# Gated causal softmax attention block with ALiBi, residual and RMS norms

A Trainium2 kernel in Tile, and a series of changes to it. Each change is traced through the code, then its result is given.

The kernel runs one layer over 256 rows of width 1024: RMS norm, the v, z, q and k projections, causal attention with distance slopes for 16 heads in eight pairs, a Silu gate, the output projection, the residual and a final RMS norm. Projection operands are split into a rounded F32R part and a remainder, and each product is three matmuls into one of eight PSUM banks. Every SBUF tile has its own place in a pool with `bufs=1`; weight rows and columns rotate through five `raw` tiles and five `wh`/`wl` pairs. Work is recorded with `Plan.add`, whose read and write keys create dependencies on tasks added earlier; `order` simulates the engines and emits the tasks sorted by start time. Under `tc.manual_schedule()` that emission order stands, and the tile framework derives the semaphore waits from the bytes each instruction touches.

## The reference

~~~python
import jax, jax.numpy as jnp
from jax import lax
import numpy as np
D_MODEL = 1024
BATCH = 1
SEQ = 256
DEPTH = 1
N_HEADS = 16
HEAD_DIM = D_MODEL // N_HEADS
N_MIXERS = 2
MOBA_BLOCK = 256
MOBA_TOPK = 3
MOBA_Q_CHUNK = 64
SB_Q_BLOCK = 128
NORM_EPS = 1e-6
kernel_name = "moba_stickbreaking_interleaved_hybrid"
def rms_norm(x, g):
    xf = x.astype(jnp.float32)
    y = xf * lax.rsqrt(jnp.mean(xf * xf, axis=-1, keepdims=True) + NORM_EPS)
    return (y * g.astype(jnp.float32)).astype(x.dtype)
def alibi_slopes(n_heads):
    return jnp.asarray(2.0 ** (-8.0 * np.arange(1, n_heads + 1) / n_heads), dtype=jnp.float32)
def moba_attention(q, k, v):
    b, h, s, dh = q.shape
    n_blk = -(-s // MOBA_BLOCK)
    s_pad = n_blk * MOBA_BLOCK
    pad = ((0, 0), (0, 0), (0, s_pad - s), (0, 0))
    qp, kp, vp = jnp.pad(q, pad), jnp.pad(k, pad), jnp.pad(v, pad)
    k_blk = kp.reshape(b, h, n_blk, MOBA_BLOCK, dh)
    v_blk = vp.reshape(b, h, n_blk, MOBA_BLOCK, dh)
    k_mean = jnp.mean(k_blk.astype(jnp.float32), axis=3)
    n_sel = min(MOBA_TOPK, n_blk - 1)
    n_chunks = s_pad // MOBA_Q_CHUNK
    slopes = alibi_slopes(h)
    scale = dh ** -0.5
    blk_ar = jnp.arange(MOBA_BLOCK)
    def one_chunk(idx):
        bi = idx // n_chunks
        q0 = (idx % n_chunks) * MOBA_Q_CHUNK
        qf = lax.dynamic_slice_in_dim(qp[bi], q0, MOBA_Q_CHUNK, axis=1).astype(jnp.float32)
        cur = q0 // MOBA_BLOCK
        t_pos = q0 + jnp.arange(MOBA_Q_CHUNK)
        kb, vb = k_blk[bi], v_blk[bi]
        own_k = lax.dynamic_index_in_dim(kb, cur, axis=1, keepdims=False).astype(jnp.float32)
        own_v = lax.dynamic_index_in_dim(vb, cur, axis=1, keepdims=False).astype(jnp.float32)
        s_own = cur * MOBA_BLOCK + blk_ar
        dist_own = (t_pos[:, None] - s_own[None, :]).astype(jnp.float32)
        logit_own = jnp.einsum('hqd,hkd->hqk', qf, own_k) * scale - slopes[:, None, None] * dist_own[None]
        logit_own = jnp.where((s_own[None, :] <= t_pos[:, None])[None], logit_own, -jnp.inf)
        if n_sel == 0:
            probs = jax.nn.softmax(logit_own, axis=-1)
            return jnp.einsum('hqk,hkd->hqd', probs, own_v)
        gate = jnp.einsum('hqd,hnd->hqn', qf, k_mean[bi])
        gate = jnp.where((jnp.arange(n_blk) < cur)[None, None, :], gate, -jnp.inf)
        _, sel = lax.top_k(gate, n_sel)
        sel_valid = sel < cur
        k_sel = jax.vmap(lambda kh, ih: kh[ih])(kb, sel).astype(jnp.float32)
        v_sel = jax.vmap(lambda vh, ih: vh[ih])(vb, sel).astype(jnp.float32)
        s_sel = sel[..., None] * MOBA_BLOCK + blk_ar
        dist_sel = (t_pos[None, :, None, None] - s_sel).astype(jnp.float32)
        logit_sel = jnp.einsum('hqd,hqnkd->hqnk', qf, k_sel) * scale - slopes[:, None, None, None] * dist_sel
        logit_sel = jnp.where(sel_valid[..., None], logit_sel, -jnp.inf)
        n_past = n_sel * MOBA_BLOCK
        logits = jnp.concatenate([logit_sel.reshape(h, MOBA_Q_CHUNK, n_past), logit_own], axis=-1)
        probs = jax.nn.softmax(logits, axis=-1)
        p_sel = probs[..., :n_past].reshape(h, MOBA_Q_CHUNK, n_sel, MOBA_BLOCK)
        p_own = probs[..., n_past:]
        return (jnp.einsum('hqnk,hqnkd->hqd', p_sel, v_sel)
                + jnp.einsum('hqk,hkd->hqd', p_own, own_v))
    outs = lax.map(one_chunk, jnp.arange(b * n_chunks))
    outs = outs.reshape(b, n_chunks, h, MOBA_Q_CHUNK, dh).transpose(0, 2, 1, 3, 4)
    return outs.reshape(b, h, s_pad, dh)[:, :, :s].astype(q.dtype)
def stick_breaking_attention(q, k, v):
    b, h, s, dh = q.shape
    n_qb = s // SB_Q_BLOCK
    scale = dh ** -0.5
    s_pos = jnp.arange(s)
    def one_block(idx):
        bi = idx // n_qb
        q0 = (idx % n_qb) * SB_Q_BLOCK
        qf = lax.dynamic_slice_in_dim(q[bi], q0, SB_Q_BLOCK, axis=1).astype(jnp.float32)
        z = jnp.einsum('hqd,hkd->hqk', qf, k[bi].astype(jnp.float32)) * scale
        t_pos = q0 + jnp.arange(SB_Q_BLOCK)
        strict = (s_pos[None, :] < t_pos[:, None])[None]
        log_1m_beta = jnp.where(strict, jax.nn.log_sigmoid(-z), 0.0)
        suffix = lax.cumsum(log_1m_beta, axis=2, reverse=True) - log_1m_beta
        w = jnp.where(strict, jnp.exp(jax.nn.log_sigmoid(z) + suffix), 0.0)
        return jnp.einsum('hqk,hkd->hqd', w, v[bi].astype(jnp.float32))
    outs = lax.map(one_block, jnp.arange(b * n_qb))
    outs = outs.reshape(b, n_qb, h, SB_Q_BLOCK, dh).transpose(0, 2, 1, 3, 4)
    return outs.reshape(b, h, s, dh).astype(q.dtype)
def mixer_branch(hn, w_in, w_out, mixer_id):
    b, s, d = hn.shape
    proj = jnp.einsum('bsd,de->bse', hn, w_in)
    q, k, v, z = jnp.split(proj, 4, axis=-1)
    to_heads = lambda t: t.reshape(b, s, N_HEADS, HEAD_DIM).transpose(0, 2, 1, 3)
    if mixer_id == 0:
        o = moba_attention(to_heads(q), to_heads(k), to_heads(v))
    else:
        o = stick_breaking_attention(to_heads(q), to_heads(k), to_heads(v))
    o = o.transpose(0, 2, 1, 3).reshape(b, s, d)
    return jnp.einsum('bse,ed->bsd', o * jax.nn.silu(z), w_out)
def setup_inputs(seed: int = 0) -> dict:
    key = jax.random.key(seed)
    k_x, k_g, k_in, k_out, k_f = jax.random.split(key, 5)
    x = jax.random.normal(k_x, (BATCH, SEQ, D_MODEL), jnp.float32)
    norm_g = 1.0 + 0.02 * jax.random.normal(k_g, (DEPTH, D_MODEL), jnp.float32)
    w_in = jax.random.normal(k_in, (DEPTH, D_MODEL, 4 * D_MODEL), jnp.float32) * D_MODEL ** -0.5
    w_out = jax.random.normal(k_out, (DEPTH, D_MODEL, D_MODEL), jnp.float32) * D_MODEL ** -0.5
    final_g = 1.0 + 0.02 * jax.random.normal(k_f, (D_MODEL,), jnp.float32)
    return {"x": x, "norm_g": norm_g, "w_in": w_in, "w_out": w_out, "final_g": final_g}
def reference(x, norm_g, w_in, w_out, final_g):
    h = x
    for i in range(DEPTH):
        h = h + mixer_branch(rms_norm(h, norm_g[i]), w_in[i], w_out[i], i % N_MIXERS)
    return rms_norm(h, final_g)
_drawn_inputs = setup_inputs
def setup_inputs(seed=0):
    import zlib
    import numpy as np
    out = dict(_drawn_inputs(seed))
    spreads = {}
    factors = {'norm_g': 6.975, 'final_g': 2.877}
    for name, (base, spread) in spreads.items():
        noise = np.random.default_rng([zlib.crc32(name.encode()), seed]).standard_normal(out[name].shape)
        drawn = base * np.exp(spread * noise) if base else spread * noise
        out[name] = __import__('jax').numpy.asarray(drawn.astype(out[name].dtype))
    for name, factor in factors.items():
        out[name] = (out[name] * factor).astype(out[name].dtype)
    return out
~~~

## The kernel

This version passes the check below.

~~~python
from contextlib import ExitStack
import concourse.bass as bass
import concourse.tile as tile
from concourse import mybir
from concourse._compat import with_exitstack
from concourse.masks import make_identity
F32 = mybir.dt.float32
F32R = mybir.dt.float32r
BF16 = mybir.dt.bfloat16
AF = mybir.ActivationFunctionType
OP = mybir.AluOpType
S = 256
D = 1024
H = 16
DH = 64
P = 128
ND = D // P
NS = S // P
NP = H // 2
EPS = 1e-6
MASKED = 3.0e38
HALF = (slice(0, DH), slice(DH, P))
BLK = ((slice(0, 128), slice(128, 256)), (slice(128, 384), slice(0, 256)))
class Plan:
    def __init__(self):
        self.tasks = []
        self.last = {}
    def add(self, engine, cost, due, fn, reads=(), writes=(), lat=0.12, slack=0.0):
        n = len(self.tasks)
        deps = set()
        for r in reads:
            w, rs = self.last.setdefault(r, (None, []))
            if w is not None:
                deps.add(w)
            rs.append(n)
        for r in writes:
            w, rs = self.last.get(r, (None, []))
            deps.update(rs)
            if w is not None:
                deps.add(w)
            self.last[r] = (n, [])
        deps.discard(n)
        self.tasks.append((engine, cost, due, fn, deps, lat, slack))
        return n
    def order(self):
        n = len(self.tasks)
        left = [len(t[4]) for t in self.tasks]
        users = [[] for _ in range(n)]
        for i, t in enumerate(self.tasks):
            for d in t[4]:
                users[d].append(i)
        ready = [0.0] * n
        open_ = {}
        for i, t in enumerate(self.tasks):
            open_.setdefault(t[0], [])
            if not left[i]:
                open_[t[0]].append(i)
        free = dict.fromkeys(open_, 0.0)
        wire = 5.4
        out = []
        for _ in range(n):
            best = None
            for e, c in open_.items():
                if not c:
                    continue
                t0 = max(free[e], min(ready[i] for i in c))
                i = min((i for i in c if ready[i] <= t0), key=lambda i: (self.tasks[i][2], i))
                if best is None or (t0, i) < best:
                    best = (t0, i)
            t0, i = best
            e, cost, due, fn, deps, lat, slack = self.tasks[i]
            open_[e].remove(i)
            if e == "SP":
                free[e] = t0 + 0.43
                wire = end = max(wire, t0 + 1.9) + cost
            else:
                free[e] = end = t0 + cost
            out.append((t0, i))
            for u in users[i]:
                ready[u] = max(ready[u], end + lat + self.tasks[u][6])
                left[u] -= 1
                if not left[u]:
                    open_[self.tasks[u][0]].append(u)
        self.starts = sorted(out)
        return [self.tasks[i][3] for _, i in self.starts]
@with_exitstack
def hybrid_trunk(ctx: ExitStack, tc: tile.TileContext, x, norm_g, w_in, w_out, final_g, out):
    nc = tc.nc
    x2 = x.rearrange("b s d -> (b s) d")
    out2 = out.rearrange("b s d -> (b s) d")
    wi = w_in[0].rearrange("(t p) e -> p t e", p=P)
    wo = w_out[0].rearrange("(t p) e -> p t e", p=P)
    one = ctx.enter_context(tc.tile_pool(name="one", bufs=1))
    ps = ctx.enter_context(tc.tile_pool(name="ps", bufs=1, space=bass.MemoryType.PSUM))
    ctx.enter_context(tc.manual_schedule())
    def sb(name, shape, dtype=F32):
        return one.tile(shape, dtype, name=name)
    xs = [sb(f"xs{j}", [P, D]) for j in range(NS)]
    gr, gT = sb("gr", [ND, P]), sb("gT", [P, ND])
    warm, tabl = sb("warm", [P, 256], BF16), sb("tabl", [P, 1])
    ident, mhalf = sb("ident", [P, P]), sb("mhalf", [P, 2])
    dist, bias = sb("dist", [P, S]), sb("bias", [P, H, S])
    zs = sb("zs", [P, ND, S])
    sb("pad0", [P, 24])
    gh, gl = sb("gh", [P, ND, S], F32R), sb("gl", [P, ND, S], F32R)
    sb("pad1", [P, 16])
    nh, nlo = sb("nh", [P, ND, S], F32R), sb("nlo", [P, ND, S], F32R)
    rbc, v, fg = sb("rbc", [P, S]), sb("v", [P, NS, D]), sb("fg", [P, D])
    ss, ms, rstd = sb("ss", [P, NS]), sb("ms", [P, NS]), sb("rstd", [P, NS])
    NRAW, NSPL = 5, 5
    raw = [sb(f"raw{i}", [P, 2 * D]) for i in range(NRAW)]
    sb("pad2", [P, 24])
    wh = [sb(f"wh{i}", [P, D], F32R) for i in range(NSPL)]
    wl = [sb(f"wl{i}", [P, D], F32R) for i in range(NSPL)]
    NQ = 2
    qq = [sb(f"qq{i}", [P, 2, S], F32R) for i in range(NQ)]
    sb("pad3", [P, 16])
    kk = [sb(f"kk{i}", [P, 2, S], F32R) for i in range(NQ)]
    kl = [sb(f"kl{i}", [P, 2, S], F32R) for i in range(NQ)]
    NN = 3
    nl = [sb(f"nl{i}", [P, 2, 384]) for i in range(NN)]
    st = [sb(f"st{i}", [P, 3, 2, 2]) for i in range(NN)]
    pT = [sb(f"pT{i}", [P, 2, 384]) for i in range(2)]
    gt = [sb(f"gt{i}", [P, S]) for i in range(2)]
    sq, rf = sb("sq", [P, NS, 3]), sb("rf", [P, NS])
    bank = [ps.tile([P, 512], F32, name=f"bank{i}") for i in range(8)]
    nc.sync.dma_start(xs[0][:, :256], x2[0:P, :256])
    nc.scalar.dma_start(gr, norm_g[0].rearrange("(t p) -> t p", p=P))
    nc.scalar.dma_start(xs[1][:, :256], x2[P:, :256])
    for i in range(2):
        a = slice(i * 512, i * 512 + 512)
        nc.sync.dma_start(raw[0][:, a], wi[:, 0, 2 * D + i * 512:2 * D + i * 512 + 512])
    nc.vector.memset(warm, 0.0)
    nc.scalar.activation(tabl, warm[:, :1], AF.Silu)
    make_identity(nc, ident)
    nc.vector.memset(mhalf, -0.5)
    plan = Plan()
    add = plan.add
    V, A, G, T, Q = "DVE", "ACT", "POOL", "PE", "SP"
    def make_dist():
        nc.gpsimd.iota(dist, pattern=[[-1, S]], base=P, channel_multiplier=1,
                       allow_small_or_imprecise_dtypes=True)
        nc.gpsimd.affine_select(dist, dist, pattern=[[-1, S]], compare_op=OP.is_ge, fill=MASKED,
                                base=P, channel_multiplier=1)
    def make_bias(h):
        nc.scalar.activation(bias[:, h, :], dist, AF.Copy, scale=2.0 ** (-8.0 * (h + 1) / H))
    ROW, UNIT = 2.74, 2.73
    PAIR = 2 * UNIT + 2.5
    V0 = 5.6
    Z0 = V0 + ND * ROW
    A0 = Z0 + ND * UNIT
    O0 = A0 + NP * PAIR
    FIRST = -1000.0
    slot = {}
    loads = 0
    def next_raw():
        nonlocal loads
        loads += 1
        return (loads - 1) % NRAW
    def dma(kb, due, dst, src, writes, reads=()):
        add(Q, kb / 345.0, due, lambda: nc.sync.dma_start(dst, src), reads, writes, lat=0.15)
    def load_x(c, j):
        a = slice(c * 256, c * 256 + 256)
        dma(128, 0.2 + c, xs[j][:, a], x2[j * P:(j + 1) * P, a], [("x", c, j)])
    def load_row(key, w, t, c0, due, parts=1):
        if t % 2 == 0 and (key, t) not in slot:
            slot[key, t] = next_raw()
        s = slot[key, t] = slot[key, t - t % 2]
        n = D // parts
        for i in range(parts):
            o = (t % 2) * D + i * n
            dma(512 / parts, due, raw[s][:, o:o + n], w[:, t, c0 + i * n:c0 + i * n + n],
                [("raw", s, t % 2, k) for k in range(2)[i if parts == 2 else 0:i + 1 if parts == 2 else 2]])
    def load_cols(key, u, c0, due):
        s = next_raw()
        slot[key, u] = slot[key, u + 1] = s
        dma(1024, due, raw[s].rearrange("p (t e) -> p t e", t=ND), wi[:, :, c0:c0 + 256],
            [("raw", s, i, k) for i in range(2) for k in range(2)])
    def cols_of(key, u):
        return raw[slot[key, u]].rearrange("p (t e) -> p t e", t=ND)[:, :, (u % 2) * P:(u % 2 + 1) * P]
    def row_of(key, t):
        return raw[slot[key, t]][:, (t % 2) * D:(t % 2 + 1) * D]
    spl = {}
    nspl = 0
    def split(key, u, src, start, parts=1, grid=None):
        nonlocal nspl
        s = spl[key, u] = nspl % NSPL
        nspl += 1
        n = D // parts
        h_, l_, src = wh[s], wl[s], src
        if grid:
            h_, l_ = (t.rearrange("p (t e) -> p t e", t=grid) for t in (h_, l_))
        for i in range(parts):
            a = slice(i * n, i * n + n) if not grid else slice(0, grid)
            ks = [i] if parts == 2 else [0, 1]
            rw = [("raw", slot[key, u], h, k) for h in [u % 2] for k in ks]
            if grid:
                rw = [("raw", slot[key, u], h, k) for h in range(2) for k in range(2)]
            hi, lo, sr = h_[:, a], l_[:, a], src[:, a]
            add(A, 0.1 + 0.93 / parts, start - 3.0, lambda hi=hi, sr=sr: nc.scalar.copy(hi, sr),
                rw, [("wh", s, k) for k in ks])
            add(V, 0.15 + 1.07 / parts, start - 1.8,
                lambda lo=lo, hi=hi, sr=sr: nc.vector.tensor_sub(lo, sr, hi.bitcast(F32)),
                rw + [("wh", s, k) for k in ks], [("wl", s, k) for k in ks])
    def split_of(s, ks=(0, 1)):
        return [(w, s, k) for w in ("wh", "wl") for k in ks]
    def mm3(acc, ah, al, bh, bl, start, stop):
        nc.tensor.matmul(acc, ah, bh, start=start, stop=False)
        nc.tensor.matmul(acc, al, bh, start=False, stop=False)
        nc.tensor.matmul(acc, ah, bl, start=False, stop=stop)
    def mm3_cols(acc, ah, al, bh, bl, start, stop):
        nc.tensor.matmul(acc, ah, bh, start=start, stop=False)
        nc.tensor.matmul(acc, ah, bl, start=False, stop=False)
        nc.tensor.matmul(acc, al, bh, start=False, stop=stop)
    def row_mm(key, t, j, b, cols, ah, al, reads, due, start, stop, first=None):
        s = spl[key, t]
        n = cols.stop - cols.start
        q = slice(j * P, (j + 1) * P)
        add(T, 0.00134 * n, due,
            lambda: mm3(bank[b][:, :n], ah[:, t, q], al[:, t, q], wh[s][:, cols], wl[s][:, cols], start, stop),
            reads + split_of(s, sorted({cols.start // 512, (cols.stop - 1) // 512})), [("b", b)])
    def cols_unit(key, u, b, due):
        s = spl[key, u]
        h_, l_ = (w[s].rearrange("p (t e) -> p t e", t=ND) for w in (wh, wl))
        def step(g):
            for d in (2 * g, 2 * g + 1):
                mm3_cols(bank[b][:, :S], h_[:, d, :], l_[:, d, :], nh[:, d, :], nlo[:, d, :], d == 0, d == ND - 1)
        for g in range(4):
            add(T, 0.683, due + 0.683 * g, lambda g=g: step(g), split_of(s) + [("n", g)], [("b", b)], lat=0.25)
    add("first", 3.3, 0, lambda: None, [], ["gr"])
    add("first", 0.6, 1, lambda: None, [], [("x", 0, 0), ("x", 0, 1)])
    for k in range(2):
        add("first", 0.8, 2 + k, lambda: None, [], [("raw", 0, 0, k)])
    slot["v", 0] = next_raw()
    for i in range(9):
        add(T, 0.21, -2000 + i, lambda: nc.tensor.matmul(bank[7][:, :256], warm[:, :P], warm, start=True, stop=True),
            [], [("b", 7)])
    def g_transpose():
        nc.tensor.transpose(bank[6][:, :ND], gr, ident[:ND, :ND])
    def x_transpose(c):
        for d in (2 * c, 2 * c + 1):
            for j in range(NS):
                o = (d % 2) * S + j * P
                nc.tensor.transpose(bank[4 + c % 2][:, o:o + P], xs[j][:, d * P:(d + 1) * P], ident)
    def x_of(d):
        return bank[4 + d // 2 % 2][:, (d % 2) * S:(d % 2) * S + S]
    load_row("v", wi, 1, 2 * D, 0.3)
    for c in range(1, 4):
        for j in range(NS):
            load_x(c, j)
        load_row("v", wi, c + 1, 2 * D, 0.3 + c)
    for t in range(5, ND):
        load_row("v", wi, t, 2 * D, 0.3 + t)
    add(T, 0.1, FIRST + 1, g_transpose, ["gr"], [("b", 6)], lat=0.25)
    add(V, 0.17, 0, lambda: nc.vector.tensor_copy(gT, bank[6][:, :ND]), [("b", 6)], ["gT"])
    for c in range(4):
        add(T, 0.45, FIRST if c == 0 else V0 + 2 * ROW * c - 2.3, lambda c=c: x_transpose(c), [("x", c, 0), ("x", c, 1)], [("b", 4 + c % 2)], lat=0.25)
        for d in (2 * c, 2 * c + 1):
            due = V0 + ROW * d - 3.2
            add(A, 0.42, due, lambda d=d: nc.scalar.activation(zs[:, d, :], x_of(d), AF.Copy, scale=gT[:, d:d + 1]),
                [("b", 4 + c % 2), "gT"], [("zs", d)])
            add(V, 0.27, due + 0.5, lambda d=d: nc.vector.tensor_copy(gh[:, d, :], zs[:, d, :]),
                [("zs", d)], [("gh", d)])
            add(V, 0.42, due + 1.0,
                lambda d=d: nc.vector.tensor_sub(gl[:, d, :], zs[:, d, :], gh[:, d, :].bitcast(F32)),
                [("zs", d), ("gh", d)], [("gl", d)])
            split("v", d, row_of("v", d), V0 + ROW * d, parts=2 if d == 0 else 1)
            for n in range(2):
                for j in range(NS):
                    row_mm("v", d, j, 2 * j + n, slice(n * 512, n * 512 + 512), gh, gl, [("gh", d), ("gl", d)],
                           V0 + ROW * d + 0.7 * (2 * n + j), d == 0, d == ND - 1)
    for j in range(NS):
        add(A, 1.3, V0 + 9 + 2 * j,
            lambda j=j: nc.scalar.activation(v[:, j, :], xs[j], AF.Square, accum_out=ss[:, j:j + 1]),
            [("x", c, j) for c in range(4)], [("v", j, 0), ("v", j, 1), ("ss", j)])
    add(V, 0.14, V0 + 12, lambda: nc.vector.tensor_scalar(ms, ss, 1.0 / D, EPS, op0=OP.mult, op1=OP.add),
        [("ss", 0), ("ss", 1)], ["ms"])
    add(G, 0.8, V0 + 12, lambda: nc.gpsimd.tensor_tensor(rstd, ms, mhalf, op=OP.pow), ["ms"], ["rstd"])
    def spread():
        for j in range(NS):
            nc.tensor.transpose(bank[6][:, j * P:(j + 1) * P], rstd[:, j:j + 1].to_broadcast([P, P]), ident)
    add(T, 0.22, FIRST, spread, ["rstd"], [("b", 6)], lat=0.25, slack=0.2)
    add(A, 0.4, V0 + 13, lambda: nc.scalar.copy(rbc, bank[6][:, :S]), [("b", 6)], ["rbc"])
    for c in range(4):
        a = slice(2 * c, 2 * c + 2)
        z2 = [("zs", 2 * c), ("zs", 2 * c + 1)]
        due = Z0 - 5 + c
        add(V, 0.62, due, lambda a=a: nc.vector.tensor_mul(zs[:, a, :], zs[:, a, :],
                                                         rbc.unsqueeze(1).to_broadcast([P, 2, S])), ["rbc"] + z2, z2)
        add(A, 0.63, due + 0.7, lambda a=a: nc.scalar.copy(nh[:, a, :], zs[:, a, :]), z2, [("nhi", c)])
        add(V, 0.62, due + 1.4,
            lambda a=a: nc.vector.tensor_sub(nlo[:, a, :], zs[:, a, :], nh[:, a, :].bitcast(F32)),
            z2 + [("nhi", c)], [("n", c)])
    for n in range(2):
        for j in range(NS):
            b, a = 2 * j + n, slice(n * 512, n * 512 + 512)
            if j == 0:
                add(A, 0.69, Z0 + 1 + n, lambda b=b, a=a, j=j: nc.scalar.activation(
                    v[:, j, a], bank[b], AF.Copy, scale=rstd[:, j:j + 1]), [("b", b), "rstd"], [("v", j, n)])
            else:
                add(V, 0.69, Z0 + 1 + n, lambda b=b, a=a, j=j: nc.vector.tensor_scalar(
                    v[:, j, a], bank[b], rstd[:, j:j + 1], None, op0=OP.mult), [("b", b), "rstd"], [("v", j, n)])
    for i in range(ND):
        start = Z0 + UNIT * i
        if i % 2 == 0:
            load_cols("z", i, 3 * D + i * P, start - 12)
        split("z", i, cols_of("z", i), start, grid=ND)
        b = 4 + i % 2
        cols_unit("z", i, b, start)
        add(A, 0.42, start + UNIT + 1, lambda i=i, b=b: nc.scalar.activation(zs[:, i, :], bank[b][:, :S], AF.Silu),
            [("b", b), "silu"], [("zs", i)])
        if i == 0:
            add(G, 1.0, 5.0, make_dist, [("gh", 1)], ["dist"])
            for k in range(NQ):
                add(G, 0.5, 6.0 + k, lambda k=k: nc.gpsimd.memset(kl[k].bitcast(F32), 0.0), [("gh", 1)], [("kl", k), ("kl", k, 0), ("kl", k, 1)])
        for h in (2 * i, 2 * i + 1):
            add(A, 0.4, Z0 + 1.3 * h, lambda h=h: make_bias(h), ["dist"], [("bias", h)])
    add(A, 1.5, A0 + 3, lambda: nc.scalar.activation(tabl, warm[:, :1], AF.Exp), [], ["silu", "exp"])
    dma(512, A0 - 12, fg, bass.AP(tensor=final_g.tensor, offset=final_g.offset, ap=[[0, P], [1, D]]), ["fg"])
    def hi_q(p, b):
        for a in range(2):
            nc.scalar.activation(qq[p % NQ][HALF[a], a, :], bank[b][HALF[a], :S], AF.Copy, scale=-(DH ** -0.5))
    def lo_q(p, b):
        t = qq[p % NQ]
        for a in range(2):
            nc.vector.scalar_tensor_tensor(t[HALF[1 - a], a, :], bank[b][HALF[a], :S], -(DH ** -0.5),
                                           t[HALF[a], a, :].bitcast(F32), op0=OP.mult, op1=OP.subtract)
    def hi_k(p, b, a):
        nc.scalar.copy(kk[p % NQ][HALF[a], a, :], bank[b][HALF[a], :S])
    def dup_k(p, a):
        t = kk[p % NQ].bitcast(F32)
        nc.sync.dma_start(t[HALF[1 - a], a, :], t[HALF[a], a, :])
    def lo_k(p, b, a):
        nc.vector.tensor_sub(kl[p % NQ][HALF[a], a, :], bank[b][HALF[a], :S],
                             kk[p % NQ][HALF[a], a, :].bitcast(F32))
    def scores(p):
        for a in range(2):
            for o, q, k in ((slice(0, 128), slice(0, 128), slice(0, 128)),
                            (slice(128, 384), slice(128, 256), slice(0, 256))):
                l = qq[p % NQ][:, a, q]
                nc.tensor.matmul(bank[4 + a][:, o], l, kk[p % NQ][:, a, k], start=True, stop=False)
                nc.tensor.matmul(bank[4 + a][:, o], l, kl[p % NQ][:, a, k], start=False, stop=True)
    def softmax_max(p, a):
        for i, (o, b) in enumerate(BLK):
            nc.vector.tensor_tensor_reduce(nl[p % NN][:, a, o], bank[4 + a][:, o], bias[:, 2 * p + a, b], scale=1.0,
                                           scalar=3.0e38, op0=OP.add, op1=OP.min,
                                           accum_out=st[p % NN][:, 0, a, i:i + 1])
    def softmax_exp(p, a):
        for i, (o, b) in enumerate(BLK):
            nc.scalar.activation(nl[p % NN][:, a, o], nl[p % NN][:, a, o], AF.Exp, scale=-1.0,
                                 bias=st[p % NN][:, 0, a, i:i + 1], accum_out=st[p % NN][:, 1, a, i:i + 1])
    def softmax_norm(p):
        s_, r = st[p % NN][:, 1], st[p % NN][:, 2]
        nc.vector.reciprocal(r, s_)
        for i, (o, b) in enumerate(BLK):
            t = nl[p % NN][:, :, o]
            nc.vector.tensor_mul(t, t, r[:, :, i:i + 1].to_broadcast([P, 2, o.stop - o.start]))
    def probs_t(p, a, b):
        for i in range(3):
            nc.tensor.transpose(bank[b][:, i * P:(i + 1) * P], nl[p % NN][:, a, i * P:(i + 1) * P], ident)
    def pv(p):
        for j, o, q in ((0, slice(0, S), slice(0, S)), (1, slice(P, S), slice(S, 384))):
            for a in range(2):
                h = 2 * p + a
                nc.tensor.matmul(bank[7][HALF[a], o], v[:, j, h * DH:(h + 1) * DH], pT[p % 2][:, a, q],
                                 start=j == 0, stop=j == 1)
    for p in range(NP):
        base = A0 + PAIR * p
        if p % 2 == 0:
            load_cols("q", p, p * P, base - 12)
            load_cols("k", p, D + p * P, base - 9)
        bq, bk = (2 * p) % 3, (2 * p + 1) % 3
        split("q", p, cols_of("q", p), base, grid=ND)
        split("k", p, cols_of("k", p), base + UNIT, grid=ND)
        cols_unit("q", p, bq, base)
        cols_unit("k", p, bk, base + UNIT)
        E = base + 2 * UNIT + 0.3
        L = E - (0, 0, 0, 0, 0, 0, 3, 9)[p]
        n, m = p % NQ, p % NN
        add(A, 0.81, base + UNIT + 0.9, lambda p=p, b=bq: hi_q(p, b), [("b", bq)], [("qh", n)])
        add(V, 0.84, base + UNIT + 1.9, lambda p=p, b=bq: lo_q(p, b), [("b", bq), ("qh", n)], [("ql", n)])
        for a in range(2):
            add(A, 0.38, L + 0.4 + 0.4 * a, lambda p=p, b=bk, a=a: hi_k(p, b, a), [("b", bk)], [("kh", n, a)])
            add(Q, 0.2, L + 0.8 + 0.4 * a, lambda p=p, a=a: dup_k(p, a), [("kh", n, a)], [("kd", n, a)])
            add(V, 0.42, L + 1.0 + 0.4 * a, lambda p=p, b=bk, a=a: lo_k(p, b, a), [("b", bk), ("kh", n, a)],
                [("kl", n, a)])
        add(T, 0.97, FIRST + E, lambda p=p: scores(p),
            [("qh", n), ("ql", n)] + [(w, n, a) for w in ("kh", "kd", "kl") for a in range(2)] + [("kl", n)],
            [("b", 4), ("b", 5)], lat=0.25, slack=0.3)
        for a in range(2):
            h = 2 * p + a
            add(V, 0.58, L + 4.2 + 0.8 * a, lambda p=p, a=a: softmax_max(p, a), [("b", 4 + a), ("bias", h)],
                [("nl", m, a)])
            add(A, 1.05, L + 5.4 + 1.2 * a, lambda p=p, a=a: softmax_exp(p, a), [("nl", m, a), "exp"],
                [("e", m, a)])
        add(V, 1.6, L + 8.4, lambda p=p: softmax_norm(p), [("e", m, 0), ("e", m, 1)], [("pn", m)])
        for a in range(2):
            b = (3, 6)[a] if p < NP - 1 else (6, 5)[a]
            add(T, 0.34, FIRST + E + 6 + a, lambda p=p, a=a, b=b: probs_t(p, a, b), [("pn", m)],
                [("b", b), ("nl", m, a), ("e", m, a)], lat=0.25, slack=0.3)
            add(A, 0.45, L + 10 + 0.5 * a, lambda p=p, a=a, b=b: nc.scalar.copy(pT[p % 2][:, a, :], bank[b][:, :384]),
                [("b", b)], [("pT", p % 2, a)])
        add(T, 0.9, FIRST + E + 9, lambda p=p: pv(p),
            [("pT", p % 2, 0), ("pT", p % 2, 1)] + [("v", j, p // 4) for j in range(NS)], [("b", 7)], lat=0.25, slack=0.3)
        add(V, 0.43, L + 13, lambda p=p: nc.vector.tensor_mul(gt[p % 2], bank[7][:, :S], zs[:, p, :]),
            [("b", 7), ("zs", p)], [("gt", p % 2)])
        add(A, 0.41, L + 13.6, lambda p=p: nc.scalar.copy(gh[:, p, :], gt[p % 2]), [("gt", p % 2)], [("gh", p)])
        add(G, 0.75, E + 14.2,
            lambda p=p: nc.gpsimd.tensor_sub(gl[:, p, :], gt[p % 2], gh[:, p, :].bitcast(F32)),
            [("gt", p % 2), ("gh", p)], [("gl", p)])
    PIECES = ([(0, slice(0, 512)), (1, slice(512, 1024))],
              [(2, slice(0, 512)), (3, slice(512, 768)), (4, slice(768, 1024))])
    for t in range(ND):
        load_row("o", wo, t, 0, O0 + ROW * min(t, 4) - 12)
    def o_mm(t, j, b, cols, due):
        row_mm("o", t, j, b, cols, gh, gl, [("gh", t), ("gl", t)], due, t == 0, t == ND - 1)
    for t in range(4):
        split("o", t, row_of("o", t), O0 + ROW * t)
        k = 0
        for j in range(NS):
            for b, cols in PIECES[j]:
                o_mm(t, j, b, cols, O0 + ROW * t + 0.5 * k)
                k += 1
    for t in range(4, ND):
        split("o", t, row_of("o", t), O0 + 4 * ROW + 0.9 * (t - 4))
    due = O0 + 4 * ROW
    for j in range(NS):
        s = next_raw()
        tail = raw[s]
        rw = [("raw", s, i, k) for i in range(2) for k in range(2)]
        r = rf[:, j:j + 1]
        rows = slice(j * P, (j + 1) * P)
        hs, ys = [], []
        for t, (b, cols) in enumerate(PIECES[j]):
            for d in range(4, ND):
                o_mm(d, j, b, cols, due)
                due += 0.7
            w = cols.stop - cols.start
            c = 0.12 + w / 900.0
            hh, y = tail[:, D + cols.start:D + cols.stop], tail[:, cols]
            hs.append(hh)
            ys.append(y)
            xc = xs[j][:, cols]
            add(V, c, due, lambda hh=hh, b=b, w=w, xc=xc: nc.vector.tensor_add(hh, bank[b][:, :w], xc),
                [("b", b)] + [("y", 0, 1)] * j, [("hh", j, t)] + rw)
            if t < 2:
                add(A, c + 0.2, due + 1, lambda hh=hh, xc=xc, j=j, t=t: nc.scalar.activation(
                    xc, hh, AF.Square, scale=D ** -0.5, accum_out=sq[:, j, t:t + 1]), [("hh", j, t)], [("sq", j, t)])
            else:
                add(V, c + 0.1, due + 0.1, lambda hh=hh, xc=xc, j=j: nc.vector.tensor_tensor_reduce(
                    xc, hh, hh, scale=1.0 / D, scalar=ms[:, j:j + 1], op0=OP.mult, op1=OP.add,
                    accum_out=sq[:, j, 2:3]), [("hh", j, t), ("ms", j)], [("sq", j, t)])
            if t == 1:
                add(V, 0.15, due + 1.5, lambda j=j: nc.vector.scalar_tensor_tensor(
                    ms[:, j:j + 1], sq[:, j, 0:1], EPS, sq[:, j, 1:2], op0=OP.add, op1=OP.add),
                    [("sq", j, 0), ("sq", j, 1), "rstd"], [("ms", j)])
        if j == 0:
            add(G, 0.8, due, lambda r=r: nc.gpsimd.tensor_tensor(r, ms[:, 0:1], mhalf[:, :1], op=OP.pow),
                [("ms", j)], [("rf", j)])
            for t in range(2):
                add(V, 0.75, due + 3 + t, lambda t=t, r=r, hs=hs, ys=ys: nc.vector.scalar_tensor_tensor(
                    ys[t], hs[t], r, fg[:, t * 512:t * 512 + 512], op0=OP.mult, op1=OP.mult),
                    [("rf", j), ("hh", j, t), "fg"], [("y", j, t)])
            add(Q, 1.5, due + 4, lambda tail=tail, rows=rows: nc.sync.dma_start(out2[rows, :], tail[:, :D]),
                [("y", j, 0), ("y", j, 1)], ["out0"])
            continue
        add(G, 0.8, due, lambda r=r: nc.gpsimd.tensor_tensor(r, sq[:, 1, 2:3], mhalf[:, :1], op=OP.pow),
            [("sq", j, 2)], [("rf", j)])
        for t in range(2):
            add(V, 0.4 + 0.3 * (1 - t), due + 1 if t else due - 1.5, lambda t=t, hs=hs, ys=ys: nc.vector.tensor_mul(
                ys[t], hs[t], fg[:, PIECES[1][t][1]]),
                [("hh", j, t), "fg"] + [("sq", j, 2)] * t, [("hg", t)])
        add(V, 0.48, due + 2, lambda r=r, hs=hs, ys=ys: nc.vector.scalar_tensor_tensor(
            ys[2], hs[2], r, fg[:, 768:D], op0=OP.mult, op1=OP.mult), [("rf", j), ("hh", j, 2), "fg"], [("y", j, 2)])
        add(Q, 0.5, due + 3, lambda rows=rows, ys=ys: nc.sync.dma_start(out2[rows, 768:D], ys[2]), [("y", j, 2)],
            ["out3"])
        add(V, 0.35, due + 2.1, lambda r=r, ys=ys: nc.vector.tensor_scalar(ys[1], ys[1], r, None, op0=OP.mult),
            [("rf", j), ("hg", 1)], [("y", j, 1)])
        add(Q, 0.5, due + 3.1, lambda rows=rows, ys=ys: nc.sync.dma_start(out2[rows, 512:768], ys[1]), [("y", j, 1)],
            ["out2"])
        add(A, 0.7, due + 2, lambda r=r, ys=ys: nc.scalar.activation(ys[0], ys[0], AF.Copy, scale=r),
            [("rf", j), ("hg", 0)], [("y", j, 0)])
        add(A, 0.45, due + 2.5, lambda rows=rows, ys=ys: nc.scalar.dma_start(out2[rows, 0:512], ys[0]), [("y", j, 0)],
            ["out1"])
    for fn in plan.order():
        fn()
_INS = ["x", "norm_g", "w_in", "w_out", "final_g"]
_OUTS = [((1, 256, 1024), "float32")]
def kernel(**inputs):
    import numpy as _np
    import concourse.bacc as _bacc
    import concourse.tile as _tile
    from concourse import mybir as _mybir
    from concourse.bass_utils import run_bass_kernel_spmd as _run
    nc = _bacc.Bacc("TRN2", target_bir_lowering=False, num_devices=1)
    arrays, args = {}, []
    for name in _INS:
        a = _np.ascontiguousarray(inputs[name])
        arrays[f"in_{name}_dram"] = a
        args.append(nc.dram_tensor(f"in_{name}_dram", a.shape, _mybir.dt.from_np(a.dtype), kind="ExternalInput").ap())
    for i, (shape, dtype) in enumerate(_OUTS):
        dt = _mybir.dt.from_np(_np.dtype(dtype))
        args.append(nc.dram_tensor(f"out_{i}_dram", shape, dt, kind="ExternalOutput").ap())
    with _tile.TileContext(nc) as tc:
        hybrid_trunk(tc, *args)
    r = _run(nc, [arrays], core_ids=[0])
    got = tuple(r.results[0][f"out_{i}_dram"] for i in range(len(_OUTS)))
    return got[0]
~~~

## The check

Each version is built for the chip and then run in the instruction-level simulator with its race detector on. The run must end, and the outputs must be finite and agree with the reference within bounds. A version can fail by a data race (a PSUM bank conflict among them), a semaphore race, a deadlock, NaN or inf, wrong values, a read of memory that it has not written, or a refusal by the build. The simulator fills memory that was never written with NaN and refuses most reads of bytes that still belong to an earlier tile. Tile gives a tile its slot at its first write; tiles of one tag take their slots in the order in which the code first writes them, while other ready work may be reordered; a deadlock over slots is found when the kernel is built.

## Change 1, to the kernel above

~~~diff
--- before.py
+++ after.py
@@ -56,7 +56,7 @@
             if not left[i]:
                 open_[t[0]].append(i)
         free = dict.fromkeys(open_, 0.0)
-        wire = 5.4
+        wire = 0.0
         out = []
         for _ in range(n):
             best = None
@@ -124,12 +124,10 @@
     gt = [sb(f"gt{i}", [P, S]) for i in range(2)]
     sq, rf = sb("sq", [P, NS, 3]), sb("rf", [P, NS])
     bank = [ps.tile([P, 512], F32, name=f"bank{i}") for i in range(8)]
-    nc.sync.dma_start(xs[0][:, :256], x2[0:P, :256])
-    nc.scalar.dma_start(gr, norm_g[0].rearrange("(t p) -> t p", p=P))
-    nc.scalar.dma_start(xs[1][:, :256], x2[P:, :256])
     for i in range(2):
         a = slice(i * 512, i * 512 + 512)
-        nc.sync.dma_start(raw[0][:, a], wi[:, 0, 2 * D + i * 512:2 * D + i * 512 + 512])
+        nc.scalar.dma_start(raw[0][:, a], wi[:, 0, 2 * D + i * 512:2 * D + i * 512 + 512])
+    nc.sync.dma_start(gr, norm_g[0].rearrange("(t p) -> t p", p=P))
     nc.vector.memset(warm, 0.0)
     nc.scalar.activation(tabl, warm[:, :1], AF.Silu)
     make_identity(nc, ident)
@@ -146,7 +144,7 @@
         nc.scalar.activation(bias[:, h, :], dist, AF.Copy, scale=2.0 ** (-8.0 * (h + 1) / H))
     ROW, UNIT = 2.74, 2.73
     PAIR = 2 * UNIT + 2.5
-    V0 = 5.6
+    V0 = 6.0
     Z0 = V0 + ND * ROW
     A0 = Z0 + ND * UNIT
     O0 = A0 + NP * PAIR
@@ -161,7 +159,7 @@
         add(Q, kb / 345.0, due, lambda: nc.sync.dma_start(dst, src), reads, writes, lat=0.15)
     def load_x(c, j):
         a = slice(c * 256, c * 256 + 256)
-        dma(128, 0.2 + c, xs[j][:, a], x2[j * P:(j + 1) * P, a], [("x", c, j)])
+        dma(128, 0.1 * c, xs[j][:, a], x2[j * P:(j + 1) * P, a], [("x", c, j)])
     def load_row(key, w, t, c0, due, parts=1):
         if t % 2 == 0 and (key, t) not in slot:
             slot[key, t] = next_raw()
@@ -227,12 +225,11 @@
                 mm3_cols(bank[b][:, :S], h_[:, d, :], l_[:, d, :], nh[:, d, :], nlo[:, d, :], d == 0, d == ND - 1)
         for g in range(4):
             add(T, 0.683, due + 0.683 * g, lambda g=g: step(g), split_of(s) + [("n", g)], [("b", b)], lat=0.25)
-    add("first", 3.3, 0, lambda: None, [], ["gr"])
-    add("first", 0.6, 1, lambda: None, [], [("x", 0, 0), ("x", 0, 1)])
+    add("first", 3.4, 0, lambda: None, [], ["gr"])
     for k in range(2):
-        add("first", 0.8, 2 + k, lambda: None, [], [("raw", 0, 0, k)])
+        add("first", 0.9, 1 + k, lambda: None, [], [("raw", 0, 0, k)])
     slot["v", 0] = next_raw()
-    for i in range(9):
+    for i in range(14):
         add(T, 0.21, -2000 + i, lambda: nc.tensor.matmul(bank[7][:, :256], warm[:, :P], warm, start=True, stop=True),
             [], [("b", 7)])
     def g_transpose():
@@ -244,6 +241,8 @@
                 nc.tensor.transpose(bank[4 + c % 2][:, o:o + P], xs[j][:, d * P:(d + 1) * P], ident)
     def x_of(d):
         return bank[4 + d // 2 % 2][:, (d % 2) * S:(d % 2) * S + S]
+    for j in range(NS):
+        load_x(0, j)
     load_row("v", wi, 1, 2 * D, 0.3)
     for c in range(1, 4):
         for j in range(NS):
@@ -256,7 +255,7 @@
     for c in range(4):
         add(T, 0.45, FIRST if c == 0 else V0 + 2 * ROW * c - 2.3, lambda c=c: x_transpose(c), [("x", c, 0), ("x", c, 1)], [("b", 4 + c % 2)], lat=0.25)
         for d in (2 * c, 2 * c + 1):
-            due = V0 + ROW * d - 3.2
+            due = V0 + ROW * d - 2.5
             add(A, 0.42, due, lambda d=d: nc.scalar.activation(zs[:, d, :], x_of(d), AF.Copy, scale=gT[:, d:d + 1]),
                 [("b", 4 + c % 2), "gT"], [("zs", d)])
             add(V, 0.27, due + 0.5, lambda d=d: nc.vector.tensor_copy(gh[:, d, :], zs[:, d, :]),
@@ -310,12 +309,11 @@
         add(A, 0.42, start + UNIT + 1, lambda i=i, b=b: nc.scalar.activation(zs[:, i, :], bank[b][:, :S], AF.Silu),
             [("b", b), "silu"], [("zs", i)])
         if i == 0:
-            add(G, 1.0, 5.0, make_dist, [("gh", 1)], ["dist"])
+            add(G, 1.0, 5.0, make_dist, [], ["dist"])
             for k in range(NQ):
-                add(G, 0.5, 6.0 + k, lambda k=k: nc.gpsimd.memset(kl[k].bitcast(F32), 0.0), [("gh", 1)], [("kl", k), ("kl", k, 0), ("kl", k, 1)])
+                add(G, 0.5, 6.0 + k, lambda k=k: nc.gpsimd.memset(kl[k].bitcast(F32), 0.0), [], [("kl", k), ("kl", k, 0), ("kl", k, 1)])
         for h in (2 * i, 2 * i + 1):
             add(A, 0.4, Z0 + 1.3 * h, lambda h=h: make_bias(h), ["dist"], [("bias", h)])
-    add(A, 1.5, A0 + 3, lambda: nc.scalar.activation(tabl, warm[:, :1], AF.Exp), [], ["silu", "exp"])
     dma(512, A0 - 12, fg, bass.AP(tensor=final_g.tensor, offset=final_g.offset, ap=[[0, P], [1, D]]), ["fg"])
     def hi_q(p, b):
         for a in range(2):
@@ -391,8 +389,8 @@
             h = 2 * p + a
             add(V, 0.58, L + 4.2 + 0.8 * a, lambda p=p, a=a: softmax_max(p, a), [("b", 4 + a), ("bias", h)],
                 [("nl", m, a)])
-            add(A, 1.05, L + 5.4 + 1.2 * a, lambda p=p, a=a: softmax_exp(p, a), [("nl", m, a), "exp"],
-                [("e", m, a)])
+            add(A, 1.05, L + 5.4 + 1.2 * a, lambda p=p, a=a: softmax_exp(p, a), [("nl", m, a)],
+                [("e", m, a)] + (["silu"] if p == a == 0 else []))
         add(V, 1.6, L + 8.4, lambda p=p: softmax_norm(p), [("e", m, 0), ("e", m, 1)], [("pn", m)])
         for a in range(2):
             b = (3, 6)[a] if p < NP - 1 else (6, 5)[a]
@@ -442,7 +440,7 @@
             ys.append(y)
             xc = xs[j][:, cols]
             add(V, c, due, lambda hh=hh, b=b, w=w, xc=xc: nc.vector.tensor_add(hh, bank[b][:, :w], xc),
-                [("b", b)] + [("y", 0, 1)] * j, [("hh", j, t)] + rw)
+                [("b", b)], [("hh", j, t)] + rw)
             if t < 2:
                 add(A, c + 0.2, due + 1, lambda hh=hh, xc=xc, j=j, t=t: nc.scalar.activation(
                     xc, hh, AF.Square, scale=D ** -0.5, accum_out=sq[:, j, t:t + 1]), [("hh", j, t)], [("sq", j, t)])
@@ -467,9 +465,9 @@
         add(G, 0.8, due, lambda r=r: nc.gpsimd.tensor_tensor(r, sq[:, 1, 2:3], mhalf[:, :1], op=OP.pow),
             [("sq", j, 2)], [("rf", j)])
         for t in range(2):
-            add(V, 0.4 + 0.3 * (1 - t), due + 1 if t else due - 1.5, lambda t=t, hs=hs, ys=ys: nc.vector.tensor_mul(
+            add(V, 0.4 + 0.3 * (1 - t), due + 1 - t, lambda t=t, hs=hs, ys=ys: nc.vector.tensor_mul(
                 ys[t], hs[t], fg[:, PIECES[1][t][1]]),
-                [("hh", j, t), "fg"] + [("sq", j, 2)] * t, [("hg", t)])
+                [("hh", j, t), "fg"], [("hg", t)])
         add(V, 0.48, due + 2, lambda r=r, hs=hs, ys=ys: nc.vector.scalar_tensor_tensor(
             ys[2], hs[2], r, fg[:, 768:D], op0=OP.mult, op1=OP.mult), [("rf", j), ("hh", j, 2), "fg"], [("y", j, 2)])
         add(Q, 0.5, due + 3, lambda rows=rows, ys=ys: nc.sync.dma_start(out2[rows, 768:D], ys[2]), [("y", j, 2)],
~~~

The change moves the opening `xs` loads into the plan, swaps queues for `gr` and `raw[0]`, drops the dummy Exp and several plan dependencies, and retimes some tasks. Two things are to be checked: whether every tail instruction on `hh`, `ys` and `sq` is still emitted after the writes it reads, and whether each `x_transpose` is emitted after the loads of its `xs` columns.

`Plan.add` ties each read key to the last added writer of that key, and `order` starts a task only after its dependencies end. In the tail, the `tensor_add` into `hh` writes `("hh", j, t)`, and the squares read it and write `("sq", j, t)`. The `ms` task is added at `t == 1`, before the `t == 2` reduce that reads `("ms", j)`. `rf` reads `("ms", 0)` or `("sq", 1, 2)`, and the multiplies by `fg` into `ys[t]` keep `("hh", j, t)` and `"fg"`.

The dropped `("y", 0, 1)` guarded no shared bytes: `next_raw` gives the two tails `raw[0]` and `raw[1]`. The dropped `("sq", j, 2)` names no operand of the multiply, the dropped `("gh", 1)` names none of `make_dist` or the `kl` memsets, and nothing reads the `tabl` that the dummy Exp wrote. Every tail read still follows its write.

`load_x(0, j)` is now added for both `j` before the loop that adds `x_transpose`. `load_x(c, j)` fills columns `c * 256` to `c * 256 + 256`; `x_transpose(c)` reads blocks `2 * c` and `2 * c + 1`, the same 256 columns, and lists `("x", c, 0)` and `("x", c, 1)`. Each transpose is emitted after both loads and waits for their data.

Verdict: it passes the check.

Result: the version passed the check.

## Change 2, on top of change 1

~~~diff
--- before.py
+++ after.py
@@ -440,7 +440,7 @@
             ys.append(y)
             xc = xs[j][:, cols]
             add(V, c, due, lambda hh=hh, b=b, w=w, xc=xc: nc.vector.tensor_add(hh, bank[b][:, :w], xc),
-                [("b", b)], [("hh", j, t)] + rw)
+                [("b", b)] + [("y", 0, 1)] * j, [("hh", j, t)] + rw)
             if t < 2:
                 add(A, c + 0.2, due + 1, lambda hh=hh, xc=xc, j=j, t=t: nc.scalar.activation(
                     xc, hh, AF.Square, scale=D ** -0.5, accum_out=sq[:, j, t:t + 1]), [("hh", j, t)], [("sq", j, t)])
@@ -465,9 +465,9 @@
         add(G, 0.8, due, lambda r=r: nc.gpsimd.tensor_tensor(r, sq[:, 1, 2:3], mhalf[:, :1], op=OP.pow),
             [("sq", j, 2)], [("rf", j)])
         for t in range(2):
-            add(V, 0.4 + 0.3 * (1 - t), due + 1 - t, lambda t=t, hs=hs, ys=ys: nc.vector.tensor_mul(
+            add(V, 0.4 + 0.3 * (1 - t), due + 1 if t else due - 1.5, lambda t=t, hs=hs, ys=ys: nc.vector.tensor_mul(
                 ys[t], hs[t], fg[:, PIECES[1][t][1]]),
-                [("hh", j, t), "fg"], [("hg", t)])
+                [("hh", j, t), "fg"] + [("sq", j, 2)] * t, [("hg", t)])
         add(V, 0.48, due + 2, lambda r=r, hs=hs, ys=ys: nc.vector.scalar_tensor_tensor(
             ys[2], hs[2], r, fg[:, 768:D], op0=OP.mult, op1=OP.mult), [("rf", j), ("hh", j, 2), "fg"], [("y", j, 2)])
         add(Q, 0.5, due + 3, lambda rows=rows, ys=ys: nc.sync.dma_start(out2[rows, 768:D], ys[2]), [("y", j, 2)],
~~~

The change adds plan reads of `("y", 0, 1)` and `("sq", j, 2)` to two groups of tail tasks and gives one multiply an earlier due time. Two things are to be checked: whether both added keys are written by tasks added earlier, leaving the plan acyclic, and whether the multiply into `ys[0]` still follows the write of `hs[0]` and the load of `fg`.

`Plan.add` collects only task numbers already in `self.last`, so a dependency always points to a smaller number. `("y", 0, 1)` is written in the `j == 0` pass, and `[("y", 0, 1)] * j` is empty in that pass and one key in the next. `("sq", j, 2)` is multiplied by `t`, so of these two multiplies only the `t = 1` one reads it, and its writer is the `t == 2` reduce, added by the piece loop before this second loop over `t`. Both keys have earlier writers, and a graph of backward edges has no circle; `order` can empty it.

The multiply into `ys[0]` has due `due - 1.5`. In `order` a due value only ranks tasks whose `ready` time has come, and a task enters `open_` when `left` reaches 0. Its reads `("hh", 1, 0)` and `"fg"` point to the `tensor_add` into `hs[0]` and the `fg` transfer. That `tensor_add` also writes all four `raw[1]` keys, so it follows the splits that read the old rows. The multiply therefore finds its operands written and its destination free.

Verdict: it passes the check.

Result: the version passed the check.

## Change 3, on top of change 1

~~~diff
--- before.py
+++ after.py
@@ -159,7 +159,7 @@
         add(Q, kb / 345.0, due, lambda: nc.sync.dma_start(dst, src), reads, writes, lat=0.15)
     def load_x(c, j):
         a = slice(c * 256, c * 256 + 256)
-        dma(128, 0.1 * c, xs[j][:, a], x2[j * P:(j + 1) * P, a], [("x", c, j)])
+        dma(128, 0.2 + c, xs[j][:, a], x2[j * P:(j + 1) * P, a], [("x", c, j)])
     def load_row(key, w, t, c0, due, parts=1):
         if t % 2 == 0 and (key, t) not in slot:
             slot[key, t] = next_raw()
@@ -217,7 +217,7 @@
         add(T, 0.00134 * n, due,
             lambda: mm3(bank[b][:, :n], ah[:, t, q], al[:, t, q], wh[s][:, cols], wl[s][:, cols], start, stop),
             reads + split_of(s, sorted({cols.start // 512, (cols.stop - 1) // 512})), [("b", b)])
-    def cols_unit(key, u, b, due):
+    def cols_unit(key, u, b, due, half=0):
         s = spl[key, u]
         h_, l_ = (w[s].rearrange("p (t e) -> p t e", t=ND) for w in (wh, wl))
         def step(g):
~~~

The change gives the `load_x` transfers later due values and adds a defaulted parameter `half` to `cols_unit`. Two things are to be checked: whether the new order on the SP queue still emits both `xs` loads of a column group before the `x_transpose` that reads them, and whether every `cols_unit` call still issues the same matmuls with `half` at its default.

`load_x` now passes due `0.2 + c`, while the `v` rows have 0.3, 1.3 and so on, so transfers for columns and weight rows alternate on SP. A due value only chooses among ready tasks in `order`. The ordering comes from keys: `load_x(c, j)` writes `("x", c, j)`, and the task for `x_transpose(c)`, added later, reads `("x", c, 0)` and `("x", c, 1)`. Its `ready` time lies after the end of both, so it sorts behind both in `self.starts`. The Trainium skill, in "DMA: Bandwidth & Descriptors", says that only the full completion count shows that data has landed; since both loads are emitted first, the framework places that wait before the transpose. The first place holds for all four groups.

`cols_unit` is called with four positional arguments for `"z"`, `"q"` and `"k"`. Its body uses `key`, `u`, `b` and `due`, and never reads `half`. Each call still adds four steps of two `d` values with three matmuls, 24 in all, with `start` at `d == 0` and `stop` at `d == 7`. The accumulation is unaltered.

Verdict: it passes the check.

Result: the version passed the check.

## Change 4, on top of change 1

~~~diff
--- before.py
+++ after.py
@@ -124,10 +124,12 @@
     gt = [sb(f"gt{i}", [P, S]) for i in range(2)]
     sq, rf = sb("sq", [P, NS, 3]), sb("rf", [P, NS])
     bank = [ps.tile([P, 512], F32, name=f"bank{i}") for i in range(8)]
+    nc.sync.dma_start(xs[0][:, :256], x2[0:P, :256])
+    nc.scalar.dma_start(xs[1][:, :256], x2[P:, :256])
+    nc.scalar.dma_start(gr, norm_g[0].rearrange("(t p) -> t p", p=P))
     for i in range(2):
         a = slice(i * 512, i * 512 + 512)
-        nc.scalar.dma_start(raw[0][:, a], wi[:, 0, 2 * D + i * 512:2 * D + i * 512 + 512])
-    nc.sync.dma_start(gr, norm_g[0].rearrange("(t p) -> t p", p=P))
+        nc.sync.dma_start(raw[0][:, a], wi[:, 0, 2 * D + i * 512:2 * D + i * 512 + 512])
     nc.vector.memset(warm, 0.0)
     nc.scalar.activation(tabl, warm[:, :1], AF.Silu)
     make_identity(nc, ident)
@@ -141,10 +143,10 @@
         nc.gpsimd.affine_select(dist, dist, pattern=[[-1, S]], compare_op=OP.is_ge, fill=MASKED,
                                 base=P, channel_multiplier=1)
     def make_bias(h):
-        nc.scalar.activation(bias[:, h, :], dist, AF.Copy, scale=2.0 ** (-8.0 * (h + 1) / H))
+        nc.scalar.activation(bias[:, h, :], dist, AF.Copy, scale=-(DH ** 0.5) * 2.0 ** (-8.0 * (h + 1) / H))
     ROW, UNIT = 2.74, 2.73
     PAIR = 2 * UNIT + 2.5
-    V0 = 6.0
+    V0 = 5.6
     Z0 = V0 + ND * ROW
     A0 = Z0 + ND * UNIT
     O0 = A0 + NP * PAIR
~~~

The change issues the first `xs` loads up front again, reorders opening transfers, lowers `V0`, and multiplies the scale in `make_bias` by `-(DH ** 0.5)`. Two things are to be checked: whether `bias` matches the sign and scale of the scores that `softmax_max` adds it to, masked entries included, and whether both loads of `xs[j][:, :256]` are ordered before `x_transpose` reads them.

`make_dist` fills masked positions of `dist` with `MASKED = 3.0e38`; partition `p` has `127 - p` of them. `make_bias(h)` now scales by `-(DH ** 0.5) * 2.0 ** (-8.0 * (h + 1) / H)`. With `DH = 64` the first factor is -8, and for `h = 0` the second is about 0.707, so the scale is about -5.66. The product, about -1.7e39, exceeds the float32 limit of 3.4e38 in size and becomes minus infinity. Heads 0 to 4 all overflow, and head 0 has the earliest due value.

The sign is a second fault. `hi_q` scales by `-(DH ** -0.5)`, so the bank holds negated scaled scores, and `softmax_max` takes a minimum, which needs a positive bias at slope scale. It reads `("bias", h)`, so `make_bias(0)` is met first.

The two opening transfers fill `xs[j][:, :256]` before the plan is emitted, and `load_x(0, j)` writes the same values again before `x_transpose(0)`, which reads both `("x", 0, j)` keys. That order holds; the activation in `make_bias` writes nonfinite numbers.

Verdict: it produces NaN or inf.

Result: the version produced NaN or inf.

~~~text
NonfiniteError: dt.float32@dist_71_set:[[256, 128], [1, 256]]_scaled_and_biased has 8128 nonfinite elements, 24.8046875%
~~~

## Change 5, to the kernel above

~~~diff
--- before.py
+++ after.py
@@ -18,7 +18,7 @@
 NS = S // P
 NP = H // 2
 EPS = 1e-6
-MASKED = 3.0e38
+MASKED = 1.0e30
 HALF = (slice(0, DH), slice(DH, P))
 BLK = ((slice(0, 128), slice(128, 256)), (slice(128, 384), slice(0, 256)))
 class Plan:
~~~

The change lowers the constant `MASKED`, which `make_dist` writes into masked positions of `dist`, from 3.0e38 to 1.0e30. Two things are to be checked: whether the fill times the smallest slope in `make_bias` still makes `softmax_exp` yield zero at every masked position, and whether the minimum in `softmax_max`, with its literal `scalar=3.0e38`, always comes from an unmasked entry.

`make_dist` now fills masked positions with 1.0e30. `make_bias` multiplies by `2.0 ** (-8.0 * (h + 1) / H)`, which runs from about 0.707 at `h = 0` to 2^-8 at `h = 15`, so masked biases lie between about 3.9e27 and 7.1e29, all finite. `softmax_exp` evaluates exp of the row's minimum minus the entry. Entries of q and k have a spread near 7, and 64 products divided by 8 leave scores many orders of magnitude below 3.9e27. The argument at a masked position is therefore about -3.9e27 or lower, and exp underflows to zero there.

`softmax_max` starts its minimum at 3.0e38 and folds in every entry. In the first block, row `p` reads bias columns 128 to 255 and has `p + 1` unmasked keys; in the second it reads columns 0 to 255 and has `p + 129`. Column `128 + p` is the diagonal, with distance 0. An unmasked entry is a score plus at most 255 times 0.707, far below 3.9e27 and 3.0e38. The minimum is always an unmasked entry, and the softmax is unaltered.

Verdict: it passes the check.

Result: the version passed the check.
